# A change to a kernel

A Trainium2 kernel in Tile. Each change is traced through the code before it is run; then its result is given, and at the end why.

## The inputs

From the reference program:

~~~python
D_MODEL = 1024
BATCH = 1
SEQ = 128
DEPTH = 2
DEC_BATCH = 1
DEC_SEQ = 256
PAST_LEN = 128
GRID_W = 64
HEAD_DIM = 64
ROPE_BASE = 10000.0
H_RET = 8
RET_CHUNK = 128
H_WIN = 8
KV_WIN = 2
G_WIN = H_WIN // KV_WIN
WINDOW = 128
Q_BLOCK = 128
H_DIFF = 6
FNET_GROUPS = 4
FNET_DIM = 64
D_FF = 256 * math.ceil(8 * D_MODEL / 3 / 256)
N_AB = (DEPTH + 1) // 2
N_CD = DEPTH // 2
AB_IN = 4 * H_RET * HEAD_DIM + (H_WIN + 2 * KV_WIN) * HEAD_DIM
AB_OUT = (H_RET + H_WIN) * HEAD_DIM
CD_IN = 3 * H_DIFF * 2 * HEAD_DIM + FNET_GROUPS * FNET_DIM
CD_OUT = H_DIFF * 2 * HEAD_DIM + FNET_GROUPS * FNET_DIM
ALPHA = (2 * DEPTH) ** 0.25
BETA = (8 * DEPTH) ** -0.25
LN_EPS = 1e-5
kernel_name = 'hybrid_retention_window_diff_fnet_dit_step'
f32 = jnp.float32
_drawn_inputs = setup_inputs
def setup_inputs(seed: int = 0) -> dict:
    key = jax.random.key(seed)
    ks = jax.random.split(key, 32)
    def nrm(k, shape, s):
        return jax.random.normal(k, shape, f32) * s
    base_lg = jnp.log1p(-(2.0 ** (-5.0 - jnp.arange(H_RET, dtype=f32))))
    return {
        'x_prompt': nrm(ks[0], (BATCH, SEQ, D_MODEL), 1.0),
        'x_sample': nrm(ks[1], (DEC_BATCH, DEC_SEQ, D_MODEL), 1.0),
        'state_ret': nrm(ks[2], (DEC_BATCH, N_AB, 2, H_RET, HEAD_DIM, HEAD_DIM), 1.0),
        'cache_win_k': nrm(ks[3], (DEC_BATCH, N_AB, PAST_LEN, KV_WIN, HEAD_DIM), 1.0),
        'cache_win_v': nrm(ks[4], (DEC_BATCH, N_AB, PAST_LEN, KV_WIN, HEAD_DIM), 1.0),
        'cache_diff_k': nrm(ks[5], (DEC_BATCH, N_CD, PAST_LEN, H_DIFF, 2, HEAD_DIM), 1.0),
        'cache_diff_v': nrm(ks[6], (DEC_BATCH, N_CD, PAST_LEN, H_DIFF, 2 * HEAD_DIM), 1.0),
        'c': nrm(ks[7], (DEC_BATCH, D_MODEL), 1.0),
        'c_ctx': nrm(ks[8], (D_MODEL,), 1.0),
        'w_mod': nrm(ks[9], (DEPTH, D_MODEL, 6 * D_MODEL), D_MODEL ** -0.5),
        'b_mod': nrm(ks[10], (DEPTH, 6 * D_MODEL), 0.02),
        'ln_g': 1.0 + nrm(ks[11], (DEPTH, 2, D_MODEL), 0.02),
        'ln_b': nrm(ks[12], (DEPTH, 2, D_MODEL), 0.02),
        'w_in_ab': nrm(ks[13], (N_AB, D_MODEL, AB_IN), D_MODEL ** -0.5),
        'w_out_ab': nrm(ks[14], (N_AB, AB_OUT, D_MODEL), BETA * AB_OUT ** -0.5),
        'ret_log_gamma': base_lg * (1.0 + nrm(ks[15], (N_AB, 2, H_RET), 0.1)),
        'ret_gn_g': 1.0 + nrm(ks[16], (N_AB, H_RET * HEAD_DIM), 0.02),
        'ret_gn_b': nrm(ks[17], (N_AB, H_RET * HEAD_DIM), 0.02),
        'win_sink': nrm(ks[18], (N_AB, H_WIN), 1.0),
        'w_in_cd': nrm(ks[19], (N_CD, D_MODEL, CD_IN), D_MODEL ** -0.5),
        'w_out_cd': nrm(ks[20], (N_CD, CD_OUT, D_MODEL), BETA * CD_OUT ** -0.5),
        'diff_lambda': nrm(ks[21], (N_CD, 4, HEAD_DIM), 0.1),
        'diff_subln_g': 1.0 + nrm(ks[22], (N_CD, 2 * HEAD_DIM), 0.02),
        'w_gate': nrm(ks[23], (DEPTH, D_MODEL, D_FF), D_MODEL ** -0.5),
        'w_up': nrm(ks[24], (DEPTH, D_MODEL, D_FF), D_MODEL ** -0.5),
        'w_down': nrm(ks[25], (DEPTH, D_FF, D_MODEL), BETA * D_FF ** -0.5),
    }
def setup_inputs(seed=0):
    import zlib
    import numpy as np
    out = dict(_drawn_inputs(seed))
    spreads = {}
    factors = {'cache_win_k': 4.963,
     'cache_win_v': 4.771,
     'ret_gn_g': 26.209,
     'ret_gn_b': 27.301,
     'win_sink': 28.264,
     'diff_subln_g': 135.428}
    for name, (base, spread) in spreads.items():
        noise = np.random.default_rng([zlib.crc32(name.encode()), seed]).standard_normal(out[name].shape)
        drawn = base * np.exp(spread * noise) if base else spread * noise
        out[name] = __import__('jax').numpy.asarray(drawn.astype(out[name].dtype))
    for name, factor in factors.items():
        out[name] = (out[name] * factor).astype(out[name].dtype)
    return out
~~~

## The kernel

This version passes the check below. Parts that the changes do not touch are left out, as marked.

~~~python
import math
from contextlib import ExitStack, nullcontext
import numpy as np
import concourse.bass as bass
import concourse.tile as tile
from concourse import mybir
from concourse._compat import with_exitstack
F32 = mybir.dt.float32
F32R = mybir.dt.float32r
I32 = mybir.dt.int32
BF16 = mybir.dt.bfloat16
AF = mybir.ActivationFunctionType
ALU = mybir.AluOpType
AX = mybir.AxisListType
PSUM = bass.MemoryType.PSUM
P = 128
D = 1024
NB = 3
KC = 8
NTOK = NB * P
D_FF = 2816
NFP = D_FF // 256
HOLD = 4
RHOLD = (3, 5)
WMODS = (((0, 5),), ((1, 5),))
# ... lines 26 to 32 stand in the diff
LOADS = (("m", 0, 1), ("kv", 0), ("m", 1, 1), ("q", 0), ("m", 2, 2), ("q", 2), ("m", 4, 2), ("kv", 4), ("q", 4), ("m", 6, 2), ("q", 6))
WORDER = ("P0 P1 G A0 B0 F0 A1 B1 P2 U H0 F1 A2 B2 F2 X H1 M H2", "G P0 P1 A0 B0 A1 B1 U P2 F0 F1 H0 A2 B2 F2 X H1 M H2")
CORDER = "V0 V1 N0 V2 C N1 N2"
DORDER = "D0 A0 D1 B0 A1 F0 U B1 D2 T A2 F1 B2 F2 K"
# ... lines 37 to 44 stand in the diff
RS_SEED = 1597066888.0
RS_SCALE = 0.7714116097807494
RS_QUAD = ((-0.65821803, 0.9064279), (-3.09083372, 2.79552175))
HEADS = 8
H_DIFF = 6
ALPHA = 4.0 ** 0.25
EPS = 1e-5
LAM_INIT = 0.8 - 0.6 * math.exp(-0.3)
NEG = -1e30
# ... lines 54 to 56 left out
def trunk_kernel(ctx: ExitStack, tc: tile.TileContext, a: dict):
    nc = tc.nc
    mm = nc.tensor.matmul
    V, S, G, SY = nc.vector, nc.scalar, nc.gpsimd, nc.sync
    def pool(name, bufs=1, **kw):
# ... lines 62 to 66 left out
    perm = ctx.enter_context(pool("perm"))
    psA = ctx.enter_context(pool("psA", 2, space=PSUM))
    dram = ctx.enter_context(tc.tile_pool(name="dram", bufs=3, space=bass.MemoryType.DRAM))
    def bankA(name):
        return psA.tile([P, 512], F32, tag="A", name=name)
    class Banks:
        def __init__(self, name, **tags):
            self.tags = tags
            self.es = ExitStack()
# ... lines 76 to 81 stand in the diff
    def small(shape, name):
        tick[0] += 1
        n = 1
        for s in shape[1:]:
            n *= s
        return perm.tile(shape, F32, tag=f"sm{n}", name=f"{name}{tick[0]}", bufs=SMALL[n])
    def big(shape, name):
        return perm.tile(shape, F32, tag="s", name=name, bufs=4)
    def mid(shape, name):
        return perm.tile(shape, F32, tag="uf", name=name, bufs=3)
# ... lines 92 to 94 left out
    def hmm(*args, **kw):
        return boost(mm, *args, **kw)
# ... lines 97 to 99 left out
        for _ in range(n):
            mm(ps[0 : lhs.shape[-1], 0 : rhs.shape[-1]], lhs, rhs, start=True, stop=True)
    craw = const.tile([P, 2, KC], F32, name="craw")
    SY.dma_start(craw[:, 0, :], a["c_ctx"].rearrange("(p k) -> p k", k=KC))
    SY.dma_start(craw[:, 1, :], a["c"][0].rearrange("(p k) -> p k", k=KC))
    ident = const.tile([P, P], F32, name="ident")
    S.dma_start(ident, a["k_ident"])
    sel = const.tile([P, 8], F32, name="sel")
    S.dma_start(sel, a["k_sel"])
    ap1, ap1_es = opened("attn_q")
    rope_of = {0: ap1.tile([P, 2, 2, 64], F32, name="rope0")}
# ... lines 111 to 114 left out
    cs = const.tile([P, 2, KC], F32, name="cs")
    cmod = const.tile([P, KC, 32], F32, name="cmod")
    V.memset(cmod, 0.0)
    S.activation(cs, craw, AF.Silu)
    S.copy(cmod[:, :, 0:2], cs.rearrange("p j k -> p k j"))
    braw = const.tile([96, P], F32, name="braw")
    S.dma_start(braw, a["b_mod"].rearrange("l (r i) -> (l r) i", i=P))
    bcol = const.tile([P, 2, 6, KC], F32, name="bcol")
    def bias_columns(pt):
        nc.tensor.transpose(pt[:, 0:96], braw, ident[0:96, 0:96])
        S.copy(bcol.rearrange("p l v k -> p (l v k)"), pt[:, 0:96])
        for v in (1, 4):
            S.activation(bcol[:, :, v, :], bcol[:, :, v, :], AF.Identity, bias=ones[:, 0:1])
    def raw_unit(src, shape, name):
        t = perm.tile([P] + shape, F32, tag="raw", name=name, bufs=5)
        SY.dma_start(t, src)
        return t
# ... lines 132 to 139 left out
    def split_unit(src, shape, name, rl=None):
        t = raw_unit(src, shape, f"raw_{name}")
        if rl is None:
            rl = (perm.tile([P] + shape, F32R, tag="wr", name=f"r_{name}", bufs=NWR),
                  perm.tile([P] + shape, F32R, tag="wl", name=f"l_{name}", bufs=NWR))
        return split(t, rl[0], rl[1])
    def rsqrt(src, n, name, scale=1.0, cols=None):
        v, vs, y, t, f0, f1 = cols or (small([P, n], f"r{c}{name}") for c in range(6))
        V.tensor_scalar(v, src, scale, EPS, ALU.mult, ALU.add)
        V.tensor_scalar(y.bitcast(I32), v.bitcast(I32), -0.5, RS_SEED, ALU.mult, ALU.add)
# ... lines 150 to 156 left out
        V.scalar_tensor_tensor(f0, t, a0, t, ALU.add, ALU.mult)
        V.scalar_tensor_tensor(f1, t, a1, t, ALU.add, ALU.mult)
        V.scalar_tensor_tensor(f0, f0, b0, y, ALU.add, ALU.mult)
        V.scalar_tensor_tensor(f1, f1, b1, f0, ALU.add, ALU.mult)
        return f1
    def ln_stats(src, name):
        st = small([P, 2, 6], "st" + name)
        V.bn_stats(st[:, 0, :], src[:, 0:512])
        V.bn_stats(st[:, 1, :], src[:, 512:1024])
        mv = small([P, 2], "mv" + name)
        V.bn_aggr(mv, st)
        return mv[:, 0:1], rsqrt(mv[:, 1:2], 1, name)
    def mod_tile(l, v):
        bm = perm.tile([P, 256], F32, tag="bm", name=f"bm{l}_{v}", bufs=2)
        if v in (2, 5):
            bsrc = a["b_mod"][l, v * D : (v + 1) * D].rearrange("(j n) -> j n", j=4)
            for j in range(4):
                S.dma_start(bm[32 * j : 32 * j + 32, :], bsrc[j : j + 1, :].broadcast_to([32, 256]))
        return bm
    def mod_pe(l, v, ps, hmm=hmm):
        w = a["w_mod"][l].rearrange("(p k) n -> p k n", k=KC)
        bm = mod_tile(l, v)
        for k in range(KC):
            t = raw_unit(w[:, k, v * D : (v + 1) * D], [D], f"rawm{l}_{v}_{k}")
            for j in range(4):
                hmm(ps[32 * j : 32 * j + 32, 0:256], cmod[:, k, :], t[:, j * 256 : (j + 1) * 256],
                    start=(k == 0), stop=(k == KC - 1))
        if v in (2, 5):
# ... lines 185 to 190 stand in the diff
        bm = mod_tile(l, v)
        z = [big([P, D], f"z{l}_{v}_{c}") for c in range(2)]
        for k in range(KC):
            t = big([P, D], f"mraw{l}_{v}_{k}")
            SY.dma_start(t, w[:, k, v * D : (v + 1) * D])
            for c in range(2):
                if k == 0:
                    S.mul(z[c], t, cs[:, c, k : k + 1])
                else:
                    with gated():
                        V.scalar_tensor_tensor(z[c], t, cs[:, c, k : k + 1], z[c], ALU.mult, ALU.add)
            yield k == KC - 1
        ps = bankA(f"mod{l}_{v}")
# ... lines 204 to 207 left out
        if v in (2, 5):
            V.scalar_tensor_tensor(bm, ps[:, 0:256], selc[:, 0:1], bm, ALU.mult, ALU.add)
        else:
            V.tensor_scalar(bm, ps[:, 0:256], selc[:, 0:1], None, ALU.mult)
        V.scalar_tensor_tensor(bm, ps[:, 256:512], selc[:, 1:2], bm, ALU.mult, ALU.add)
        out.append((bm, ps))
    def modc_tile(name):
        return perm.tile([P, 2, KC], F32, tag="modc", name=f"modc{name}", bufs=6)
    def mod_cols(mp, l, v, pt):
        t = modc_tile(f"{l}_{v}")
        for q in range(2):
            hmm(pt[:, q * 8 : q * 8 + 8], mp[:, q * P : (q + 1) * P], sel, start=True, stop=True)
        for c in range(2):
            V.tensor_tensor(t[:, c, :].rearrange("p (j q) -> p q j", q=2),
                            pt[:, 0:16].rearrange("p (q c j) -> p c q j", q=2, c=2)[:, c, :, :],
                            bcol[:, l, v, :].rearrange("p (j q) -> p q j", q=2), ALU.add)
        return t
    def mod_now(l, v, ps):
        mp = mod_pe(l, v, ps, mm)
        m[l, v] = mod_scratch(mp, f"{l}_{v}") if v in (2, 5) else mod_cols(mp, l, v, ps)
    def mod_scratch(mp, name):
        sc = dram.tile([2, 4, 256], F32, tag="gs", name=f"gs{name}")
        for cnd in range(2):
            for j in range(4):
                SY.dma_start(sc[cnd, j : j + 1, :], mp[32 * j + cnd : 32 * j + cnd + 1, :])
        return sc
    def new_u(name):
        ur = perm.tile([P, KC, NTOK], F32R, tag="ur", name=f"ur{name}")
        ul = perm.tile([P, KC, NTOK], F32R, tag="ul", name=f"ul{name}")
        return ur, ul
    def acc_stats(src, junk, sums, name):
        w = perm.tile([P, 8], F32, tag="lnw", name="lnw" + name, bufs=NLNW)
        V.tensor_scalar(w[:, 0:1], sums[:, 0:1], sums[:, 1:2], -1.0 / D, ALU.add, ALU.mult)
        S.activation(junk, src, AF.Square, bias=w[:, 0:1], accum_out=w[:, 1:2])
        return w
    def var_rsqrt(w, name):
        return rsqrt(w[:, 1:2], 1, name, 1.0 / D, [w[:, c : c + 1] for c in range(2, 8)])
    junk = [None]
    def make_xh(x, xh, w, name, fast=False):
        rs = var_rsqrt(w, name)
        nmr = w[:, 2:3]
        last = V.tensor_scalar(nmr, w[:, 0:1], rs, None, ALU.mult)
        if fast:
            V.tensor_scalar(xh, x, rs, nmr, ALU.mult, ALU.add)
        else:
            S.activation(xh, x, AF.Identity, bias=nmr, scale=rs)
        return last
    def make_u_half(b, xh, uf, sh, sc, u, bank, name, hb, fast=False):
        ur, ul = u
        c = cond_of(b)
        cols = slice(b * P, (b + 1) * P)
        pt = bank(f"pu{name}_{hb}")
        for q in range(4):
            k = hb * 4 + q
            boost(nc.tensor.transpose, pt[:, q * P : (q + 1) * P], xh[:, k * P : (k + 1) * P], ident)
        for q in range(4):
            k = hb * 4 + q
            if fast and q >= 2:
                V.tensor_scalar(uf[:, q, :], pt[:, q * P : (q + 1) * P], sc[:, c, k : k + 1], sh[:, c, k : k + 1],
                                ALU.mult, ALU.add)
            else:
                S.activation(uf[:, q, :], pt[:, q * P : (q + 1) * P], AF.Identity,
                             bias=sh[:, c, k : k + 1], scale=sc[:, c, k : k + 1])
        ks = slice(hb * 4, hb * 4 + 4)
        S.copy(ur[:, ks, cols], uf)
        return V.tensor_tensor(ul[:, ks, cols], uf, ur[:, ks, cols], ALU.subtract)
    def ln_chain(b, x, s, sums, lnv, name, junk, fast=False, final=False):
        w = acc_stats(s, junk, sums, "a" + name)
        for h in (slice(0, 512), slice(512, 1024)):
            V.scalar_tensor_tensor(x[:, h], s[:, h], w[:, 0:1], lnv[:, 0, h], ALU.add, ALU.mult)
# ... lines 278 to 294 left out
    def norm_x(x, w, lnv, name):
        rs = var_rsqrt(w, "a" + name)
# ... lines 297 to 302 left out
    def in_block(ps, u, units, b, width, col=0, first=True, last=True):
        n = sum(un[2] for un in units)
        i = 0
        for r, lo, nk, k0 in units:
# ... lines 307 to 312 left out
    def transpose_to(dst, srcs, pt):
        n = len(srcs)
        for i, s_ in enumerate(srcs):
            boost(nc.tensor.transpose, pt[:, i * P : (i + 1) * P], s_, ident)
        S.copy(dst, pt[:, 0 : n * P].rearrange("p (n t) -> p n t", n=n))
    def cat_split(cat, k0, n, cols, ps):
        r, lo = cat
        v = ps.rearrange("p (n t) -> p n t", n=n)
        S.copy(r[:, k0 : k0 + n, cols], v)
        V.tensor_tensor(lo[:, k0 : k0 + n, cols], v, r[:, k0 : k0 + n, cols], ALU.subtract)
# ... lines 323 to 354 left out
    def w_out_phase(l, pre, cat, x, gt, lnv, u2, sh2, sc2, wx, hh, bankTO, mods):
        bk = Banks(f"pw{l}", W=3, V=1)
# ... lines 357 to 385 left out
        def head(b):
# ... lines 387 to 393 left out
            pt = bankTO(f"ht{l}_{b}")
# ... lines 395 to 402 left out
    def ffn_phase(l, u2, x, lnp, hh, wx_es, pto, get_g, lnv, steps, keep, late, tail_units, tail_block, tail_mod):
# ... lines 404 to 419 left out
        held = {}
# ... lines 421 to 484 left out
        def last_down(b):
# ... lines 486 to 488 left out
            if b == 1 or l == 1:
                order = [(list(hf) + list(rf), nh) for nh in range(2)]
            else:
                order = [(fcs, nh) for fcs in ((hf, rf) if b == 0 else (rf, hf)) if len(fcs) for nh in range(2)]
# ... lines 493 to 518 left out
    def open_cat(l):
        catp, es = opened(f"cat{l}", side="right")
# ... lines 521 to 556 left out
    def start_phase(u, ap, pto):
        w_in = a["w_in_ab"][0].rearrange("(k p) n -> p k n", p=P)
        wm = a["w_mod"][0].rearrange("(p k) n -> p k n", k=KC)
        bk = Banks("pst", X=4)
# ... lines 561 to 570 left out
        def load_mod(k0, nk):
            ts = []
# ... lines 573 to 593 left out
        for b in range(NB):
            mu, rs = ln_stats(xs[b], f"bi{b}")
# ... lines 596 to 611 left out
        def first_u(k0, nk, ps):
            ks = slice(k0, k0 + nk)
            mp = perm.tile([P, 256], F32, tag="bm", name=f"mp{k0}", bufs=2)
# ... lines 615 to 618 left out
            else:
                got = hmm(ps[:, 0:8], mp[:, 0:P], sel, start=True, stop=True)
            for c in range(2):
                V.tensor_tensor(modt[:, c, :, ks], ps[:, 0 : 4 * nk].rearrange("p (c v j) -> p c v j", c=2, v=2)[:, c, :, :],
                                bcol[:, 0, 0:2, ks], ALU.add)
            if k0 == 0:
                with tc.issue_after(got.ins):
                    keep_busy(NFILL, acc[5], idle[:, 0:P], idle)
            uf = sp.tile([P, 2, NTOK], F32, tag="ufs", name=f"ufs{k0}", bufs=2)[:, 0:nk, :]
            for i in range(nk):
                k = k0 + i
                pt = ps[:, P:512] if i == 1 else pto("T", f"pui{k}")
                for b in range(NB):
                    hmm(pt[:, b * P : (b + 1) * P], xs[b][:, k * P : (k + 1) * P], ident, start=True, stop=True, is_transpose=True)
                for c, cols in ((0, slice(0, P)), (1, slice(P, NTOK))):
                    if k % 2 == 0:
                        S.activation(uf[:, i, cols], pt[:, cols], AF.Identity, bias=modt[:, c, 0, k : k + 1], scale=modt[:, c, 1, k : k + 1])
                    else:
                        V.tensor_scalar(uf[:, i, cols], pt[:, cols], modt[:, c, 1, k : k + 1], modt[:, c, 0, k : k + 1], ALU.mult, ALU.add)
# ... lines 638 to 640 left out
        ps = mod_sums(*msteps[0])
        for i, (k0, nk) in enumerate(msteps):
            first_u(k0, nk, ps)
            if i + 1 < len(msteps):
                ps = mod_sums(*msteps[i + 1])
            kr = range(k0, k0 + nk)
            for b in range(NB):
                in_block(wkv_of[b], u, [u_wkv[k] for k in kr], b, 256, 0, k0 == 0, k0 + nk == KC)
            for b in range(NB):
                in_block(wq_of[b], u, [u_wq[k] for k in kr], b, 512, 0, k0 == 0, k0 + nk == KC)
        SY.dma_start(rope_of[0], a["k_rope"].rearrange("b p s d -> p b s d"))
        sp_es.close()
        cat, cat_es = open_cat(0)
        early, early_es = opened("early", side="right")
        mt = [pl.tile([P, 4, 384], F32, name=f"mt{i}") for i, pl in enumerate((early, ap1))]
        gm = [pl.tile([P, 2, 2, 256], F32, name=f"gm{i}") for i, pl in enumerate((early, ap1))]
        o_k, o_v = a["o_win_k"], a["o_win_v"]
        wkT = early.tile([P, 2, 512], F32, name="wkT")
        wv = early.tile([P, 4, P], F32, name="wv")
        for b in range(NB):
            ps = wkv_of[b]
            kd = early.tile([P, 2, 2, 64], F32, tag="kdup", name=f"kdup{b}", bufs=2)
            S.copy(wv[:, b, :], ps[:, P : 2 * P])
            if b == 0:
                S.copy(kd[:, :, 0, :], ps[:, 0:P].rearrange("p (h d) -> p h d", d=64))
                SY.dma_start(o_k[0, 0], kd[:, :, 0, :])
                SY.dma_start(o_v[0, 0].rearrange("t k d -> t (k d)"), wv[:, 0, :])
# ... lines 668 to 671 left out
            transpose_to(wkT[:, :, b * P : (b + 1) * P], [kf[:, i * P : (i + 1) * P] for i in range(2)], pto("T", f"twk{b}"))
        kc_ = early.tile([P, 2, 2, 64], F32, tag="kdup", name="kdup_c", bufs=2)
        for q in range(2):
            SY.dma_start(kc_[:, :, q, :], a["cache_win_k"][0, 0])
        SY.dma_start(wv[:, 3, :], a["cache_win_v"][0, 0].rearrange("t k d -> t (k d)"))
        kcf = kc_.rearrange("p k q d -> p (k q d)")
        transpose_to(wkT[:, :, 384:512], [kcf[:, i * P : (i + 1) * P] for i in range(2)], pto("T", "twkc"))
        wqT = ap.tile([P, 4, NTOK], F32, tag="qk", name="wqT", bufs=2)
        for b in range(NB):
            q_block(ap, wq_of[b], wqT, b, f"wq{b}", pto("T", f"twq{b}"))
        bk.close()
        return cat, cat_es, early, early_es, mt, gm, wkT, wv, wqT
    def q_evac(ap, ps, b, name):
        t = mid([P, 512], f"t1{name}")
# ... lines 686 to 690 left out
    def q_block(ap, ps, qT, b, name, pt):
        t = q_evac(ap, ps, b, name)
        transpose_to(qT[:, :, b * P : (b + 1) * P], [t[:, i * P : (i + 1) * P] for i in range(4)], pt)
        return t
    def mixer_ab(u, cat, early, early_es, ap, ap_es, pto, mt, gm, wkT, wv, wqT, mods):
        w_in = a["w_in_ab"][0].rearrange("(k p) n -> p k n", p=P)
        o_s = a["o_state"]
        def slab2(c0, c1, name):
            units = []
            for i in range(4):
                t = perm.tile([P, 2, 512], F32, tag="raw", name=f"raw_{name}_{i}", bufs=5)
                for q, cc in enumerate((c0, c1)):
                    SY.dma_start(t[:, :, q * 256 : (q + 1) * 256], w_in[:, 2 * i : 2 * i + 2, cc : cc + 256])
                r = perm.tile([P, 2, 512], F32R, tag="wr", name=f"r_{name}_{i}", bufs=NWR)
                lo = perm.tile([P, 2, 512], F32R, tag="wl", name=f"l_{name}_{i}", bufs=NWR)
# ... lines 706 to 719 stand in the diff
            gn = big([P, 2, 512], "gn")
# ... lines 721 to 767 stand in the diff
                    while state["n1"] < min(state["n2"] + WDEPTH, len(items)):
                        win1(*items[state["n1"]])
                        state["n1"] += 1
                    win2(*items[state["n2"]])
                    state["n2"] += 1
            half = {}
            def rqk_slab(hh, units):
                qk = ap.tile([P, 4, NTOK], F32, tag="qk", name=f"rqk{hh}", bufs=2)
                ksc = ap2.tile([P, 4, 2, 64], F32, tag="ksc", name=f"ksc{hh}", bufs=1)
                prev = None
                def finish(b, t):
                    transpose_to(qk[:, :, b * P : (b + 1) * P], [t[:, i * P : (i + 1) * P] for i in range(4)],
                                 bankA(f"trqk{hh}_{b}"))
                for b in range(NB):
                    ps = bankA(f"rqk{hh}_{b}")
# ... lines 783 to 792 left out
                half[hh] = [qk, ksc, None, None]
                def rest():
                    finish(*prev)
                    for c in range(2):
                        g_ = gm[hh][:, c, :, :]
                        V.tensor_tensor(g_, qk[:, c, P:NTOK].unsqueeze(1).broadcast_to([P, 2, 256]), g_, ALU.mult)
                return rest
            def rvg_slab(hh, units, rest):
                rv = ap2.tile([P, NB, 256], F32, tag="rv", name=f"rv{hh}", bufs=2)
                rg = big([P, NB, 256], f"rg{hh}")
                for b in range(NB):
                    ps = bankA(f"rvg{hh}_{b}")
                    in_block(ps, u, units, b, 512)
                    if b == 0:
                        rest()
                    S.copy(rv[:, b, :], ps[:, 0:256])
                    S.activation(rg[:, b, :], ps[:, 256:512], AF.Tanh, scale=0.5)
                    V.scalar_tensor_tensor(rg[:, b, :], rg[:, b, :], 1.0, ps[:, 256:512], ALU.add, ALU.mult)
                half[hh][2] = rv
                half[hh][3] = rg
# ... lines 813 to 819 stand in the diff
                        hmm(pss[par][:, c * P : (c + 1) * P], qk[rows, 2 + c, 0:P], qk[rows, c, 0:P], start=True, stop=True)
                mv_ = mt[hh][:, :, P : 2 * P].rearrange("p (c q) t -> p q c t", q=2)
                for par in range(2):
# ... lines 823 to 841 stand in the diff
                ro = half[hh][4][:, b, :]
                S.copy(ro, po[:, 0:256])
                if b > 0:
                    V.tensor_tensor(ro, po[:, 256:512], ro, ALU.add)
                return ro
            def ret_norm(hh, b, ro):
                rg = half[hh][3]
                st = small([P, 4, 6], "rst")
                mv = small([P, 4, 2], "rmv")
# ... lines 851 to 854 left out
                rs = rsqrt(mv[:, :, 1], 4, "ret")
                for q in range(4):
                    r_ = ro[:, q * 64 : q * 64 + 64]
                    V.tensor_scalar(r_, r_, mv[:, q, 0:1], rs[:, q : q + 1], ALU.subtract, ALU.mult)
                hs = slice(256 * hh, 256 * hh + 256)
                V.tensor_tensor(ro, ro, gn[:, 0, hs], ALU.mult)
                V.tensor_tensor(ro, ro, gn[:, 1, hs], ALU.add)
                V.tensor_tensor(ro, ro, rg[:, b, :], ALU.mult)
                pt = pto("T", f"rot{hh}_{b}")
                for i in range(2):
                    boost(nc.tensor.transpose, pt[:, i * P : (i + 1) * P], ro[:, i * P : (i + 1) * P], ident)
                cat_split(cat, 2 * hh, 2, slice(b * P, (b + 1) * P), pt[:, 0:256])
            def ret_state(hh):
                qk, ksc, rv = half[hh][0:3]
                sp = pto("O", f"st{hh}")
                for q in range(4):
                    hmm(sp[:, q * 64 : q * 64 + 64], ksc[:, q, :, :].rearrange("p r d -> p (r d)"),
                        rv[:, 0, q * 64 : q * 64 + 64], start=True, stop=True)
                so = mid([P, 256], f"so{hh}")
# ... lines 874 to 877 left out
            def av_prompt(hh, at):
                rv = half[hh][2]
                po = pto("O", f"po{hh}_0")
                for q in range(4):
                    hmm(po[:, q * 64 : q * 64 + 64], at[:, q % 2, q // 2, :], rv[:, 0, q * 64 : q * 64 + 64], start=True, stop=True)
                return ret_out(hh, 0, po)
            def av_sample(hh, b, ats):
                rv = half[hh][2]
                po = pto("O", f"po{hh}_{b}")
                ic = slice((b - 1) * P, b * P)
                for c in range(2):
                    for r_ in range(2):
                        hmm(po[:, 256 + c * P : 256 + (c + 1) * P], gm[hh][:, c, r_, ic], s0[:, r_, 2 * hh + c, :],
                            start=(r_ == 0), stop=(r_ == 1))
                    for q in (2 * c, 2 * c + 1):
                        for ji in range(2):
                            hmm(po[:, q * 64 : q * 64 + 64], ats[q][:, ji, ic], rv[:, 1 + ji, q * 64 : q * 64 + 64],
                                start=(ji == 0), stop=(ji == 1))
# ... lines 896 to 902 stand in the diff
                ret_state(hh)
                return r0, r1, r2
            units, rest, outs, made = {}, {}, {}, {}
            def load_qk(hh):
                units["q", hh] = slab2(256 * hh, 512 + 256 * hh, f"rqk{hh}")
            def load_vg(hh):
                units["v", hh] = slab2(1024 + 256 * hh, 1536 + 256 * hh, f"rvg{hh}")
            def qk(hh):
                rest[hh] = rqk_slab(hh, units["q", hh])
            def vg(hh):
                rvg_slab(hh, units["v", hh], rest[hh])
            def tables():
                ab_tables(mt, gm, lgb, lgc, tb)
# ... lines 916 to 918 left out
            def norm(i):
                ret_norm(i // NB, i % NB, outs[i // NB][i % NB])
            def load_rest():
                SY.dma_start(gn[:, 0, :], bc(a["ret_gn_g"][0:1, :]))
                SY.dma_start(gn[:, 1, :], bc(a["ret_gn_b"][0:1, :]))
                for r_ in range(2):
                    sv = a["state_ret"][0, 0, r_].rearrange("(c q) d v -> q d c v", q=2)
                    for q in range(2):
                        hs = slice(64 * q, 64 * q + 64)
                        SY.dma_start(s0[hs, r_, :, hs], sv[q])
                V.tensor_scalar(gn, gn, 0.5, None, ALU.mult)
            def end_early():
                early_es.close()
                wxr, made["es"] = opened("wxr", side="right")
                made["pre"] = [wo_unit(0, 1, i, extra_rl(wxr, 3, f"p{i}")) for i in KORDER[0][:3]]
            def end_ab():
                ap2_es.close()
# ... lines 936 to 942 stand in the diff
        lmt = mid([P, 4, 64], "lmt")
        SY.dma_start(lmt.rearrange("p r d -> p (r d)"), bc(a["diff_lambda"][0].rearrange("r d -> (r d)").unsqueeze(0)))
        lpr = mid([P, 2, 64], "lpr")
        V.tensor_tensor(lpr, lmt.rearrange("p (g s) d -> p g s d", s=2)[:, :, 0, :],
                        lmt.rearrange("p (g s) d -> p g s d", s=2)[:, :, 1, :], ALU.mult)
        lsm = perm.tile([P, 2], F32, name="lsm")
        V.tensor_reduce(lsm, lpr, AX.X, ALU.add)
        S.activation(lsm, lsm, AF.Exp)
        nlam = perm.tile([P, 1], F32, name="nlam")
        V.tensor_tensor(nlam, lsm[:, 1:2], lsm[:, 0:1], ALU.subtract)
        V.tensor_scalar(nlam, nlam, -LAM_INIT, None, ALU.add)
# ... lines 954 to 957 left out
    def cd_slab(si):
        w_in = a["w_in_cd"][0].rearrange("(k p) n -> p k n", p=P)
        units = []
        for i in range(4):
            r, lo = split_unit(w_in[:, 2 * i : 2 * i + 2, si * 512 : (si + 1) * 512], [2, 512], f"cd{si}_{i}")
            units.append((r, lo, 2, 2 * i))
        return units
    def cd_block(u, units, si, b):
        ps = bankA(f"cd{si}_{b}")
        op = in_block(ps, u, units, b, 512)
        with tc.issue_after(op.ins):
            keep_busy(NBUSY, bankA("idle_d"), u[0][:, 0, 0:P], units[0][0][:, 0, :])
        return q_evac(None, ps, b, f"cd{si}_{b}")
    def mixer_cd(u, cat, pto, u1, t1):
# ... lines 972 to 974 left out
        bk = Banks("pcd", S=4)
# ... lines 976 to 978 left out
        if True:
            nlam, sub = lamd["nlam"], lamd["sub"]
            dqT = ap.tile([P, H_DIFF, NTOK], F32, name="dqT")
            dkT = ap.tile([P, H_DIFF, 512], F32, name="dkT")
            dv = ap.tile([P, 4, 768], F32, name="dv")
            fz = ap.tile([P, NB, 256], F32, name="fz")
            ckf = a["cache_diff_k"][0, 0].rearrange("t h m d -> t (h m d)")
            for i, n in ((0, 4), (4, 2)):
                t = mid([P, 512], f"ck{i}")
                SY.dma_start(t[:, 0 : n * P], ckf[:, i * P : (i + n) * P])
                transpose_to(dkT[:, i : i + n, 384:512], [t[:, j * P : (j + 1) * P] for j in range(n)], pto("T", f"tck{i}"))
            def qk_slab(si, units, before=None, t0=None):
                prev = None
                def finish(b, t):
                    cols = slice(b * P, (b + 1) * P)
                    ch = [t[:, i * P : (i + 1) * P] for i in range(4)]
                    if si == 0:
                        transpose_to(dqT[:, 0:4, cols], ch, bankA(f"tcd{si}_{b}"))
                    elif si == 1:
                        pt = bankA(f"tcd{si}_{b}")
                        transpose_to(dqT[:, 4:6, cols], ch[0:2], pt)
                        transpose_to(dkT[:, 0:2, cols], ch[2:4], pt[:, 256:512])
                    else:
                        transpose_to(dkT[:, 2:6, cols], ch, bankA(f"tcd{si}_{b}"))
                for b in range(NB):
                    if b == 0 and t0 is not None:
                        t = t0
                    else:
                        ps = bankA(f"cd{si}_{b}")
# ... lines 1008 to 1020 left out
            def sc1(b, h):
                nk = 1 if b == 0 else 3
                k0 = 0 if b == 0 else P
                w = nk * P
                nm = small([P, 2], "dnm")
                sums = small([P, 2], "dsum")
                pss = []
                for m in range(2):
                    rows = slice(64 * m, 64 * m + 64)
# ... lines 1030 to 1035 left out
                for m in range(2):
                    t = ap.tile([P, 384], F32, tag="p", name=f"dp{b}_{h}_{m}", bufs=5)
                    S.activation(t[:, 0:w], pss[m][:, 0:w], AF.Exp, bias=nm[:, m : m + 1], scale=0.125,
                                 accum_out=sums[:, m : m + 1])
                    pm.append(t)
                st_of[b, h] = (pm, sums)
            def sc2(b, h):
                nk = 1 if b == 0 else 3
# ... lines 1044 to 1048 left out
                if b == 0:
                    pT = ap.tile([P, nk, P], F32, tag="pT0", name=f"dpT{b}_{h}", bufs=6)
                else:
                    pT = ap.tile([P, nk, P], F32, tag="pT", name=f"dpT{b}_{h}", bufs=12)
                transpose_to(pT, [pm[0][:, i * P : (i + 1) * P] for i in range(nk)], pto("T", f"td{b}_{h}"))
                pT_of[b, h] = pT
            items = [(b, h) for h in range(H_DIFF) for b in range(NB)]
# ... lines 1056 to 1064 left out
            def pv1(b):
                tiles = [0] if b == 0 else [1, 2, 3]
# ... lines 1067 to 1069 left out
                for hs in ((4, 5), (0, 1, 2, 3)):
                    ps = bankA(f"dpv{b}_{hs[0]}")
                    for n_, h in enumerate(hs):
                        for i, tl in enumerate(tiles):
                            hmm(ps[:, n_ * P : (n_ + 1) * P], pT_of[b, h][:, i, :], dv[:, tl, h * P : (h + 1) * P],
                                start=(i == 0), stop=(i == len(tiles) - 1))
                    w = len(hs) * P
                    V.tensor_copy(o[:, hs[0] * P : hs[0] * P + w], ps[:, 0:w])
                    for n_, h in enumerate(hs):
                        S.activation(sq, ps[:, n_ * P : (n_ + 1) * P], AF.Square, accum_out=ss[:, h : h + 1])
                pvst[b] = (o, ss)
            def pv2(b):
                o, ss = pvst.pop(b)
                rs = rsqrt(ss, H_DIFF, "diff", 1.0 / 128.0)
                for h in range(H_DIFF):
                    oh = o[:, h * P : (h + 1) * P]
                    V.scalar_tensor_tensor(oh, oh, rs[:, h : h + 1], sub, ALU.mult, ALU.mult)
                for i, n in ((0, 4), (4, 2)):
                    pt = pto("T", f"dot{b}_{i}")
                    for j in range(n):
                        boost(nc.tensor.transpose, pt[:, j * P : (j + 1) * P], o[:, (i + j) * P : (i + j + 1) * P], ident)
                    cat_split(cat, i, n, slice(b * P, (b + 1) * P), pt[:, 0 : n * P])
            def fourier(sample):
                T = 256 if sample else P
                c0 = P if sample else 0
                for e in range(2):
                    y = mid([P, 2, 256], f"y{int(sample)}_{e}")
                    ps = pto("O", f"y{int(sample)}_{e}")
                    for cs_ in range(2):
                        nt = T // P
                        for tb in range(nt):
                            rhs = ct[:, cs_, tb, :] if sample else cp[:, cs_, :]
                            hmm(ps[:, cs_ * T : (cs_ + 1) * T], fz[:, (1 + tb) if sample else 0, e * P : (e + 1) * P], rhs,
                                start=(tb == 0), stop=(tb == nt - 1))
                    S.copy(y[:, :, 0:T], ps[:, 0 : 2 * T].rearrange("p (s t) -> p s t", s=2))
                    pz = pto("O", f"z{int(sample)}_{e}")
                    for cs_ in range(2):
                        hmm(pz[:, 0:T], ce[:, cs_, :], y[:, cs_, 0:T], start=(cs_ == 0), stop=(cs_ == 1))
                    cat_split(cat, 6 + e, 1, slice(c0, c0 + T), pz[:, 0:T])
# ... lines 1109 to 1115 left out
            scores(2 * NB)
            u3 = slab(3)
            for b in range(NB):
                ps = bankA(f"cd4_{b}")
# ... lines 1120 to 1124 left out
            scores(4 * NB)
            for b in range(NB):
                ps = bankA(f"cd3_{b}")
# ... lines 1128 to 1131 left out
            cpe = mid([P, 2, 2, P], "cpe")
# ... lines 1133 to 1137 left out
            scores(6 * NB)
            fourier(False)
            fourier(True)
            def close_cd():
                ap_es.close()
                bk.close()
            run_order(CORDER, {"V": pv1, "N": pv2, "C": close_cd})
    u = new_u("0")
    xin = [a["x_prompt"][0], a["x_sample"][0, 0:P, :], a["x_sample"][0, P : 2 * P, :]]
    m = {}
    xscr = dram.tile([NB, P, D], F32, tag="xscr", name="xscr")
    for l in range(2):
        pto = Banks(f"pto{l}", T=1, O=1)
        tick_to = [0]
        def bankTO(name):
            tick_to[0] += 1
            return pto("TO"[tick_to[0] % 2], name)
# ... lines 1155 to 1167 stand in the diff
            pre, wxr_es = [], None
        les = ExitStack()
        lnp = les.enter_context(pool(f"ln{l}"))
        x = [lnp.tile([P, D], F32, name=f"x{l}_{b}") for b in range(NB)]
        junk[0] = lnp.tile([P, D], BF16, name=f"junk{l}")
        gt = load_g(lnp, m[l, 2], f"g1_{l}")
        for b in range(NB):
            SY.dma_start(x[b], xin[b] if l == 0 else xscr[b])
            if b == 0:
# ... lines 1177 to 1179 left out
        hh = tuple(lnp.tile([P, NHEAD, NTOK], F32R, name=f"hh{q}{l}") for q in "rl")
        w_out_phase(l, pre, cat, x, gt, lnv, u2, m[l, 3], m[l, 4], wx, hh, bankTO, WMODS[l])
        if wxr_es is not None:
            wxr_es.close()
        cat_es.close()
        lnv2 = load_lnv(lnp, l, 1)
        if l == 0:
# ... lines 1187 to 1194 left out
            def tail_mod(i):
                if i < len(TMODS):
                    ll, v = TMODS[i]
                    mod_now(ll, v, bankA(f"tm{ll}_{v}"))
            def tail_block():
                m["t1"] = cd_block(m["u"], m["s1"], 1, 0)
        else:
            def at_end():
                pass
            def keep(b, xb):
                dst = a["o_prompt"][0] if b == 0 else a["o_sample"][0, (b - 1) * P : b * P, :]
                for h in (slice(0, 512), slice(512, 1024)):
# ... lines 1207 to 1210 left out
        def all_mods(todo):
            for ll, v in todo:
# ... lines 1213 to 1215 left out
                nm = f"{ll}_{v}"
                if v in (2, 5):
                    m[ll, v] = mod_scratch(out[0][0], nm)
                else:
                    m[ll, v] = mod_cols(out[0][0], ll, v, out[0][1])
# ... lines 1221 to 1235 left out
        ffn_phase(l, u2, x, lnp, hh, wx_es, pto, lambda: load_g(lnp, m[l, 5], f"g2_{l}"), lnv2, steps, keep, late,
# ... lines 1237 to 1239 left out
_INS = ["x_prompt", "x_sample", "state_ret", "cache_win_k", "cache_win_v", "cache_diff_k", "cache_diff_v", "c", "c_ctx",
        "w_mod", "b_mod", "ln_g", "ln_b", "w_in_ab", "w_out_ab", "ret_log_gamma", "ret_gn_g", "ret_gn_b", "win_sink",
# ... lines 1242 to 1301 left out
~~~

## The check

Each version is built for the chip and then run in the instruction-level simulator with its race detector on. The run must end, and the outputs must be finite and agree with the reference within bounds. A version can fail by a data race, a semaphore race, a deadlock, NaN or inf, wrong values, a read of memory that it has not written, or a refusal by the build. The simulator fills memory that was never written with NaN and refuses most reads of bytes that still belong to an earlier tile. Tile gives a tile its slot at its first write; tiles of one tag take their slots in the order in which the code first writes them, while other ready work may be reordered; a deadlock over slots is found when the kernel is built.

## Change 1, to the kernel above

~~~diff
--- before.py
+++ after.py
@@ -26,7 +26,7 @@
 TMODS = ()
 SMODS = (((1, 1), (1, 0), (1, 3), (1, 4), (1, 2)), ())
 NLNW = 8
-AORDER = "Q0 R0 W8 T G0 D V0 M0 Q1 W24 M1 G1 C0 E M2 N1 R1 N2 V1 C1 X N0 N4 N3 N5"
+AORDER = "Q0 R0 W4 T G0 D V0 M0 Q1 W12 M1 G1 C0 E M2 N1 R1 N2 V1 C1 X N0 N4 N3 N5"
 NIDLE = (5, 4)
 NFILL = 2
 NBUSY = 12
@@ -37,8 +37,9 @@
 NWR = 5
 NHEAD = 2
 MSTEP = 4
+MBATCH = 4
 KORDER = ((2, 3, 0, 1), (3, 0, 1, 2))
-WDEPTH = 3
+WDEPTH = 2
 RGB = 1
 SMALL = {1: 16, 2: 24, 4: 8, 6: 12, 8: 3, 12: 4, 24: 3}
 BOOST = 600
@@ -76,6 +77,8 @@
             self.pool = self.es.enter_context(pool(name, 1, space=PSUM))
         def __call__(self, tag, name):
             return self.pool.tile([P, 512], F32, tag=tag, name=name, bufs=self.tags[tag])
+        def pair(self, tag, name):
+            return self.pool.tile([P, 2, 512], F32, tag=tag, name=name, bufs=self.tags[tag])
         def close(self):
             self.es.close()
     tick = [0]
@@ -185,6 +188,22 @@
             V.tensor_tensor(bm, ps[:, 0:256], bm, ALU.add)
         else:
             V.tensor_copy(bm, ps[:, 0:256])
+        return bm
+    def mod_batches(l, v):
+        w = a["w_mod"][l].rearrange("(p k) n -> p k n", k=KC)
+        bm = mod_tile(l, v)
+        for k0 in range(0, KC, MBATCH):
+            ts = [raw_unit(w[:, k, v * D : (v + 1) * D], [D], f"rawm{l}_{v}_{k}") for k in range(k0, k0 + MBATCH)]
+            ps = bankA(f"mod{l}_{v}_{k0}")
+            order = [MBATCH - 1] + list(range(MBATCH - 1))
+            for n, i in enumerate(order):
+                for j in range(4):
+                    hmm(ps[32 * j : 32 * j + 32, 0:256], cmod[:, k0 + i, :], ts[i][:, j * 256 : (j + 1) * 256],
+                        start=(n == 0), stop=(n == MBATCH - 1))
+            if k0 > 0 or v in (2, 5):
+                V.tensor_tensor(bm, ps[:, 0:256], bm, ALU.add)
+            else:
+                V.tensor_copy(bm, ps[:, 0:256])
         return bm
     def mod_steps(l, v, out):
         w = a["w_mod"][l].rearrange("(p k) n -> p k n", k=KC)
@@ -706,14 +725,14 @@
                 split(t, r, lo)
                 units.append((r, lo, 2, 2 * i))
             return units
-        bk = Banks("pab", S=3, M=1)
+        bk = Banks("pab", S=2)
         ap2, ap2_es = opened("attn_ab")
         tb, tb_es = opened("tables")
         lgb, lgc = ab_decay()
         if True:
             sink = ap2.tile([P, 2, HEADS], F32, name="sink")
             SY.dma_start(sink[:, 0, :], bc(a["win_sink"][0:1, :]))
-            wm = ap2.tile([P, 2, P], F32, name="wm")
+            wm = mid([P, 2, P], "wm")
             SY.dma_start(wm, a["k_wmask"].rearrange("s p c -> p s c"))
             V.tensor_scalar(sink[:, 1, :], sink[:, 0, :], -1.0, None, ALU.mult)
             lambda_setup()
@@ -721,47 +740,58 @@
             s0 = big([P, 2, 4, P], "s0")
             G.memset(s0, 0.0)
             wst = {}
-            def win1(b, h):
-                nk = 1 if b == 0 else 3
-                w = nk * P
+            identb = ap2.tile([P, P], BF16, name="identb")
+            V.tensor_copy(identb, ident)
+            wmb = ap2.tile([P, 2, P], BF16, name="wmb")
+            V.tensor_copy(wmb, wm)
+            def win1(b, c):
+                w = P if b == 0 else 3 * P
                 k0 = 0 if b == 0 else P
-                c, q, kv = h // 2, h % 2, h // 4
-                rows = slice(64 * q, 64 * q + 64)
-                ps = bk("S", f"ws{b}_{h}")
-                hmm(ps[:, 0:w], wqT[rows, c, b * P : (b + 1) * P], wkT[rows, kv, k0 : k0 + w], start=True, stop=(b == 0))
+                kv = c // 2
+                hs = slice(2 * c, 2 * c + 2)
+                ps = bk.pair("S", f"ws{b}_{c}")
+                for q in range(2):
+                    rows = slice(64 * q, 64 * q + 64)
+                    hmm(ps[:, q, 0:w], wqT[rows, c, b * P : (b + 1) * P], wkT[rows, kv, k0 : k0 + w], start=True, stop=(b == 0))
                 if b > 0:
                     mc = 1 if b == 1 else 0
-                    hmm(ps[:, mc * P : (mc + 1) * P], ident, wm[:, b - 1, :], start=False, stop=True)
-                nm = small([P, 1], "wnm")
-                es = small([P, 1], "wes")
-                sm = small([P, 1], "wsm")
-                V.reduce_max(nm, ps[:, 0:w], AX.X)
-                V.tensor_scalar(nm, nm, -0.125, sink[:, 1, h : h + 1], ALU.mult, ALU.min)
-                pt = early.tile([P, 384], F32, tag="p", name=f"wp{b}_{h}", bufs=4)
-                S.activation(pt[:, 0:w], ps[:, 0:w], AF.Exp, bias=nm, scale=0.125, accum_out=sm)
-                S.activation(es, sink[:, 0, h : h + 1], AF.Exp, bias=nm)
-                wst[b, h] = (pt, es, sm)
-            wpo = {}
-            def win2(b, h):
+                    for q in range(2):
+                        hmm(ps[:, q, mc * P : (mc + 1) * P], identb, wmb[:, b - 1, :], start=False, stop=True)
+                nm = small([P, 2], "wnm")
+                es = small([P, 2], "wes")
+                sm = small([P, 2], "wsm")
+                V.reduce_max(nm, ps[:, :, 0:w], AX.X)
+                V.scalar_tensor_tensor(nm, nm, -0.125, sink[:, 1, hs], ALU.mult, ALU.min)
+                V.tensor_tensor(es, nm, sink[:, 0, hs], ALU.add)
+                pts = []
+                for q in range(2):
+                    pt = early.tile([P, 384], F32, tag="p", name=f"wp{b}_{c}_{q}", bufs=4)
+                    S.activation(pt[:, 0:w], ps[:, q, 0:w], AF.Exp, bias=nm[:, q : q + 1], scale=0.125,
+                                 accum_out=sm[:, q : q + 1])
+                    pts.append(pt)
+                S.activation(es, es, AF.Exp)
+                wst[b, c] = (pts, es, sm)
+            def win2(b, c):
                 nk = 1 if b == 0 else 3
                 w = nk * P
                 tiles = [0] if b == 0 else [1, 2, 3]
-                c, q, kv = h // 2, h % 2, h // 4
-                pt, es, sm = wst.pop((b, h))
+                kv = c // 2
+                pts, es, sm = wst.pop((b, c))
                 V.tensor_tensor(sm, sm, es, ALU.add)
                 V.reciprocal(sm, sm)
-                V.tensor_scalar(pt[:, 0:w], pt[:, 0:w], sm, None, ALU.mult)
-                pT = ap2.tile([P, 3, P], F32, tag="pT", name=f"wpT{b}_{h}", bufs=5)
-                transpose_to(pT[:, 0:nk, :], [pt[:, i * P : (i + 1) * P] for i in range(nk)], pto("T", f"tw{b}_{h}"))
-                if q == 0:
-                    wpo[0] = pto("O", f"wpo{b}_{c}")
-                po = wpo[0]
+                pTs = []
+                for q, pt in enumerate(pts):
+                    V.tensor_scalar(pt[:, 0:w], pt[:, 0:w], sm[:, q : q + 1], None, ALU.mult)
+                    pT = ap2.tile([P, 3, P], F32, tag="pT", name=f"wpT{b}_{c}_{q}", bufs=5)
+                    transpose_to(pT[:, 0:nk, :], [pt[:, i * P : (i + 1) * P] for i in range(nk)], pto("T", f"tw{b}_{c}_{q}"))
+                    pTs.append(pT)
+                po = pto("O", f"wpo{b}_{c}")
                 for i in range(nk):
-                    hmm(po[64 * q : 64 * q + 64, 0:P], wv[:, tiles[i], kv * 64 : kv * 64 + 64], pT[:, i, :],
-                        start=(i == 0), stop=(i == nk - 1))
-                if q == 1:
-                    cat_split(cat, 4 + c, 1, slice(b * P, (b + 1) * P), po[:, 0:P])
-            items = [(b, h) for b in range(NB) for h in range(HEADS)]
+                    for q in range(2):
+                        hmm(po[64 * q : 64 * q + 64, 0:P], wv[:, tiles[i], kv * 64 : kv * 64 + 64], pTs[q][:, i, :],
+                            start=(i == 0), stop=(i == nk - 1))
+                cat_split(cat, 4 + c, 1, slice(b * P, (b + 1) * P), po[:, 0:P])
+            items = [(b, c) for b in range(NB) for c in range(4)]
             state = {"n1": 0, "n2": 0}
             def window(upto):
                 while state["n2"] < upto:
@@ -813,7 +843,8 @@
             def sc_prompt(hh):
                 qk = half[hh][0]
                 at = ap2.tile([P, 2, 2, P], F32, tag="pT", name=f"atp{hh}", bufs=5)
-                pss = [bk("S", f"rsp{hh}_{par}") for par in range(2)]
+                pp = bk.pair("S", f"rsp{hh}")
+                pss = [pp[:, par, :] for par in range(2)]
                 for c in range(2):
                     for par in range(2):
                         rows = slice(64 * par, 64 * par + 64)
@@ -823,19 +854,22 @@
                     V.scalar_tensor_tensor(at[:, par, :, :], pss[par][:, 0:256].rearrange("p (c t) -> p c t", c=2), 0.125,
                                            mv_[:, par, :, :], ALU.mult, ALU.mult)
                 return at
-            def sc_sample(hh, q):
+            def sc_sample(hh, c):
                 qk = half[hh][0]
-                c, par = q // 2, q % 2
-                rows = slice(64 * par, 64 * par + 64)
-                at = ap2.tile([P, 2, 256], F32, tag="pT", name=f"at{hh}_{q}", bufs=5)
-                ps = bk("S", f"rs{hh}_{q}")
+                ps = bk.pair("S", f"rs{hh}_{c}")
                 for ji in range(2):
-                    hmm(ps[:, ji * 256 : ji * 256 + 256], qk[rows, 2 + c, (1 + ji) * P : (2 + ji) * P],
-                        qk[rows, c, P:NTOK], start=True, stop=True)
-                for ji in range(2):
-                    V.scalar_tensor_tensor(at[:, ji, :], ps[:, ji * 256 : ji * 256 + 256], 0.125,
-                                           mt[hh][:, q, P - P * ji : P - P * ji + 256], ALU.mult, ALU.mult)
-                return at
+                    for par in range(2):
+                        rows = slice(64 * par, 64 * par + 64)
+                        hmm(ps[:, par, ji * 256 : ji * 256 + 256], qk[rows, 2 + c, (1 + ji) * P : (2 + ji) * P],
+                            qk[rows, c, P:NTOK], start=True, stop=True)
+                ats = []
+                for par in range(2):
+                    at = ap2.tile([P, 2, 256], F32, tag="pT", name=f"at{hh}_{c}_{par}", bufs=5)
+                    for ji in range(2):
+                        V.scalar_tensor_tensor(at[:, ji, :], ps[:, par, ji * 256 : ji * 256 + 256], 0.125,
+                                               mt[hh][:, 2 * c + par, P - P * ji : P - P * ji + 256], ALU.mult, ALU.mult)
+                    ats.append(at)
+                return ats
             def ret_out(hh, b, po):
                 if len(half[hh]) == 4:
                     half[hh].append(big([P, NB, 256], f"ro{hh}"))
@@ -896,7 +930,7 @@
                 return ret_out(hh, b, po)
             def ret_core(hh):
                 ap_ = sc_prompt(hh)
-                ats = [sc_sample(hh, q) for q in range(4)]
+                ats = sc_sample(hh, 0) + sc_sample(hh, 1)
                 r0 = av_prompt(hh, ap_)
                 r1 = av_sample(hh, 1, ats)
                 r2 = av_sample(hh, 2, ats)
@@ -936,7 +970,7 @@
                 ap_es.close()
                 bk.close()
             run_order(AORDER, {"Q": load_qk, "G": load_vg, "R": qk, "V": vg, "W": window, "T": tables, "C": core, "N": norm,
-                               "D": load_rest, "E": end_early, "X": end_ab, "M": lambda i: mods[i](bk)})
+                               "D": load_rest, "E": end_early, "X": end_ab, "M": lambda i: mods[i]()})
         return made["pre"], made["es"]
     lamd = {}
     def lambda_setup():
@@ -1155,13 +1189,13 @@
         if l == 0:
             cat, cat_es, early, early_es, *first = start_phase(u, ap1, pto)
         if l == 0:
-            def mod_ab(v, bk):
-                mp = mod_pe(0, v, bk("M", f"mod0_{v}"))
+            def mod_ab(v):
+                mp = mod_batches(0, v)
                 if v == 2:
                     m[0, v] = mod_scratch(mp, f"0_{v}")
                 else:
-                    m[0, v] = mod_cols(mp, 0, v, bk("M", f"modt0_{v}"))
-            pre, wxr_es = mixer_ab(u, cat, early, early_es, ap1, ap1_es, pto, *first, [lambda bk, v=v: mod_ab(v, bk) for v in (2, 3, 4)])
+                    m[0, v] = mod_cols(mp, 0, v, bankA(f"modt0_{v}"))
+            pre, wxr_es = mixer_ab(u, cat, early, early_es, ap1, ap1_es, pto, *first, [lambda v=v: mod_ab(v) for v in (2, 3, 4)])
         else:
             cat, cat_es = open_cat(1)
             mixer_cd(u, cat, pto, m["s1"], m["t1"])
~~~

### Trace

1. The hunks.
- `AORDER`: W8, W24 become W4, W12; `WDEPTH` 3 to 2; new `MBATCH = 4`.
- `Banks.pair`: a PSUM tile `[P, 2, 512]` fp32, two banks.
- `mod_batches`: tags `raw` (5), `bm` (2), psA `A` (2).
- `Banks("pab", S=2)`: tag M goes; `wm` moves to tag `uf` (3).
- `win1`/`win2`: two heads per item; new bf16 `identb`, `wmb`; tags `sm2` (24), `p` (4), `pT` (5), T, O.
- `sc_prompt`, `sc_sample`, `ret_core`: pair tiles.
- `mod_ab`: `mod_batches` and `bankA`.

2. PSUM banks. Before: psA 2, pto T and O 2, pab 3+1 = 4, total 8. After: pab is 2 × 2 banks = 4, total 8. A pair is 4096 bytes per partition and each half is 2048, so `ps[:, q, ...]` lies in its own bank. Every matmul output is at most 384 columns within one half.

3. Counts. `items` has 3 × 4 = 12 entries; W4 covers b = 0, W12 ends at index 11. With `WDEPTH = 2`: n2 = 0 issues win1(0), win1(1), win2(0); n2 = 5 issues win1(6), win2(5); n2 = 11 issues win2(11) only. After W4, win1(4) is pending and holds 2 `p` tiles. At most 2 items × 2 = 4 `p` tiles live, equal to `bufs=4`: win1(n+1) takes the slots of item n-1, whose transposes were traced earlier. The S pair is last read by the Exp inside `win1`, so the pending item holds no S slot.

4. Tag `sm2`, 24 slots. Each `win1` takes three; `es` and `sm` live until `win2`. Item 4 holds two from W4 to W12; between lie T G0 D V0 M0 Q1. `rvg_slab`, `load_rest` and `mod_batches` call no `small`; `ab_tables` is not printed. Peak in W12 is about six live, far under 24.

5. Row tiles in `win1`. q = 0 uses `rows` 0:64 and q = 1 uses 64:128: different row tiles. The Trainium skill, PSUM — Partial Sum Buffer, states that different row tiles may not write one bank together. They write `ps[:, 0, ...]` and `ps[:, 1, ...]`, different banks. The mask matmul has K = 128 and follows a K = 64 write in the same bank; the skill's measured collision is between row tiles of one tiling mode, and a full-array matmul covers the rows of the earlier one, both traced against the same tile.

6. Accumulation in `win1`. For b = 1: `start=True` on bank 0 clears bank 0 only, writes columns 0:384; the same for bank 1. The mask matmul, `start=False`, adds on columns 128:256 of each bank, where bits are set. For b = 2, columns 0:128. Both operands are bf16, output fp32: legal. `identb` and `wmb` are written by `V.tensor_copy` before any `win1`. The identity is exact in bf16. If the mask holds 0 and `NEG = -1e30`, bf16 keeps the fp32 exponent range, so it stays finite; exp of about -1.25e29 is 0. The contents of `k_wmask` are left out.

7. Softmax arithmetic. `V.reduce_max(nm, ps[:, :, 0:w], AX.X)` reads `[P, 2, w]` and reduces the inner axis to `[P, 2]`, as `tensor_reduce(lsm, lpr, AX.X)` does in shape. It spans two banks; the Trainium skill, Advanced Engine Details and Errata, says trn2 may read several banks in one instruction. `scalar_tensor_tensor(nm, nm, -0.125, sink[:, 1, hs], mult, min)` gives min(-max/8, -sink); both inputs start at partition 0. `es = exp(nm + sink)` with nm ≤ -sink is at most 1. `sm + es` is at least about 1, since either the max term or the sink term is exp(0). Heads: hs = 2c, 2c+1; kv = c//2 equals h//4 (c = 3, h = 6, 7, kv = 1).

8. Same bank, two engines. VectorE's `reduce_max` precedes ScalarE's Exp through `nm`, a data dependency. Both Exps run on ScalarE. No overlap of readers.

9. `win2` interleaves two groups in `po`. Order: i = 0 q = 0 start, i = 0 q = 1 start, then i = 1, 2 without. q = 0 writes partitions 0:64, q = 1 writes 64:128. Does the second start clear the first group's bits? The zero region is the bank times the quadrants written: quadrants 2 and 3 only, so quadrants 0 and 1 keep their bits. Both are K = 128, column tiles on disjoint partitions, which is allowed. `cat_split` reads `po[:, 0:P]`, all written.

10. Slots in `win2`. T has one slot: transpose q = 0, `S.copy` to `pT`, release, then q = 1. Two `pT` live of 5. O is taken after both and released by `cat_split`.

11. Retention. `sc_prompt`: par 0 goes to bank 0, par 1 to bank 1, columns c·128, each start and stop. `sc_sample(hh, c)`: same split, columns 0:256 and 256:512; a second start clears bits, not data. Index `2*c + par` equals the old q, and the list order gives `ats[q]` for q = 0..3. Live `pT`: `atp` plus four = 5 = `bufs`, and the window has finished by W12. S pairs: third pair waits for the reads in `sc_prompt`, which need nothing later.

12. `mod_batches`. Batch 0 loads k = 0..3 into four of five `raw` slots; `order` is [3, 0, 1, 2]. The first matmul needs `ts[3]`, so all four must be resident. Other `raw` tiles: `slab2` splits each at once into `wr`/`wl`. At M0 (after V0) earlier units are consumed. At M1, Q1's four raws need `wr` slots: five slots, G0's four released by V0, so all split. At M2, G1's raws need `wr` slots while Q1's four are held until R1, which is traced after M2. G1 unit 0 takes the fifth slot; units 1, 2, 3 cannot split until R1 runs.

13. Following that. G1 raws 1..3 hold three `raw` slots, leaving two; M2 batch 0 needs four at once. It must wait for R1's matmuls. R1 reads Q1's units and needs `bankA` slots. Tag A tiles are first written in code order: `mod0_4_0`, `mod0_4_4`, `modt0_4` come before `rqk1_0`. The first write of `mod0_4_0` needs `ts[3]`, the fourth raw.

14. Is the wait a cycle? `rqk1_0` waits behind `mod0_4_0` for its A slot; `mod0_4_0` waits for `ts[3]`; `ts[3]` needs a `raw` slot, with G1 raws 1..3 plus `ts[0]`, `ts[1]` filling all five; `ts[0]`, `ts[1]` are read only after the start matmul; G1 raws need `wr` slots; those are freed by `in_block` for all three blocks of R1. E also precedes M2, and `wo_unit` uses `extra_rl` tiles, probably through `raw`; its lines are left out and would not free anything.

15. Why the old code escaped. It used `bk("M")` for the sums, off tag A, so R1's `bankA` tiles waited only on V0 and could run first, freeing `wr`. C0 uses S, O and `big`, not A. The splits of G1 units 1..3 are traced before M2, but other ready work may move past them, so only the tag order binds. Sizes check: the `raw` tiles of Q1, G1 and M2 are `[2, 512]` or `[1024]` fp32, one slot each. The body of `split` is left out; its `r` and `lo` outputs are the printed `wr`/`wl` tiles with `NWR = 5`.

16. Does natural order matter? With two free slots, order [0, 1, 2, 3] would stream; here n = 0 is i = 3, which demands four slots. M0 and M1 have five free and complete.

17. Weighing. The attention and retention rewrites close on banks, quadrants and slot counts. At M2 the printed lines give a slot cycle: A order, `ts[3]`, `raw`, `wr`, R1. It holds on every schedule if tag A is written in code order, and would be found at build. The forecast is a deadlock.

Verdict before the run: it deadlocks (chance of passing: 14 in 100).

### Result

The version deadlocked.

~~~text
DeadlockException: Deadlock detected!
Tile r_rvg1_1_1696 (needed by I-1698, InstTensorCopy from kernel.py::139) is waiting for a slot of tag 'wr' of pool 'perm' (bufs=5); all of that tag's slots are held by r_rqk1_0_1290, r_rqk1_1_1297, r_rqk1_2_1304, r_rqk1_3_1311, r_rvg1_0_1689.
Tile rawm0_4_2_1817 (needed by I-1818, InstDMACopy from kernel.py::133) is waiting for a slot of tag 'raw' of pool 'perm' (bufs=5); all of that tag's slots are held by raw_rvg1_1_1693, raw_rvg1_2_1700, raw_rvg1_3_1707, rawm0_4_0_1813, rawm0_4_1_1815.
If the tiles on a line above must be live at the same time, raise bufs= for their tag or give some of them another tag.
  line 1332, in kernel: with tile.TileContext(nc) as tc:
~~~

## Trying a fix

Steps 12 to 14 found this. The `raw` line shows `raw_rvg1_1` to `raw_rvg1_3` plus `rawm0_4_0` and `rawm0_4_1`; the `wr` line shows four `r_rqk1` tiles and `r_rvg1_0`. The repair lets M2 consume its first raws with two slots: restore natural order.

~~~diff
--- before.py
+++ after.py
@@ -196,5 +196,5 @@
             ts = [raw_unit(w[:, k, v * D : (v + 1) * D], [D], f"rawm{l}_{v}_{k}") for k in range(k0, k0 + MBATCH)]
             ps = bankA(f"mod{l}_{v}_{k0}")
-            order = [MBATCH - 1] + list(range(MBATCH - 1))
+            order = list(range(MBATCH))
             for n, i in enumerate(order):
                 for j in range(4):
~~~

The first matmuls of `mod0_4_0` need only `rawm0_4_0`, already resident, and its release admits `rawm0_4_2`. Two `raw` slots then carry both batches, tag A passes to `rqk1_0`, and R1 frees `wr`. The sums keep their terms and the start flag stays at n = 0. The risk is a fault hidden so far in the pair tiles, the bf16 mask or the left-out lines; the counts of steps 2 to 11 close, so a pass is likely. Chance of passing: 85 in 100.

The patched version passed the check.

The run confirms that consuming the batch in load order lets the build finish with two free `raw` slots at M2, and the check found no second fault behind the deadlock; the patched version was not run on a chip. The patch cures the fault for the check. It gives up the change's start on the last tile, which made each batch wait for all four raws; `MBATCH` and the rest stay.

## Why change 1 failed

The deciding rule stands with the check: tiles of one tag are first written in code order. At M2 that places `ps = bankA(f"mod{l}_{v}_{k0}")` ahead of R1's `bankA(f"rqk{hh}_{b}")`, and R1's matmuls are what free `wr`. The message does not name this link; it follows from the code.

Before the change, `mod_pe` consumed each raw in load order and summed in `bk("M", ...)`, off tag `A`.

On a chip. The build stops while the instructions are being ordered, so no program exists and nothing reaches a chip.

The trace in hindsight. The forecast was right. Step 12 decided it with its slot count, and steps 13 and 14 closed the cycle. The message's holders match that count; the tile it names as waiting is `ts[2]`, ahead of `ts[3]`. Step 16's streaming in natural order is what the patched version does, and it passed.

Steps 4 (`ab_tables`), 6 (`k_wmask`), 12 and 13 (R1's read of Q1's units in `rqk_slab`), 14 (that read and `wo_unit`) and 15 (`split`) rested on left-out lines. The message shows no `wo_unit` tile among the holders. Step 5's case of a full-array matmul after a row tile was a guess. The patched version keeps those lines, which settles nothing about the chip.

To carry over. When a change makes a batch of tiles of one tag resident together, or moves an accumulator onto a shared PSUM tag, count the free slots at each call site. Then check whether the holders are released only by work that comes later in that shared tag's write order.
